# A change to a kernel

A Trainium2 kernel in Tile. Each change is traced through the code before it is run; then its result is given, and at the end why.

## The inputs

From the reference program:

~~~python
D_MODEL = 1024
BATCH = 1
SEQ = 1024
DEPTH = 1
CTX_LEN = 256
GRID_W = 64
D_MIX = D_MODEL
W_A = D_MIX // 4
W_B = D_MIX // 4
W_C = D_MIX // 4
W_D = D_MIX - W_A - W_B - W_C
MLSTM_HEADS = 4
MLSTM_HD = W_A // MLSTM_HEADS
MLSTM_CHUNK = 64
SGU_GROUPS = 4
SGU_GD = W_B // SGU_GROUPS
SGU_CHUNK = 128
CONV_WIDTH = 31
CONV_PAD = CONV_WIDTH // 2
S5_P = 16
S5_GROUPS = W_D // S5_P
S5_N = 64
D_FF = -(-8 * D_MODEL // (3 * 256)) * 256
ALPHA = (2 * DEPTH) ** 0.25
BETA = (8 * DEPTH) ** -0.25
LN_EPS = 1e-5
OFF_B = 4 * W_A + 4 * MLSTM_HEADS
OFF_C = OFF_B + 2 * W_B
OFF_D = OFF_C + 2 * W_C
P_IN = OFF_D + W_D
kernel_name = 'hybrid_parallel_mlstm_sgu_conv_s5_dit'
_first_inputs = setup_inputs
_narrow_inputs = setup_inputs
~~~

The reference program's inputs, by name, type and shape:

~~~text
x: float32 [1, 1024, 1024]
c: float32 [1, 1024]
ctx: float32 [1, 256, 1024]
c_ctx: float32 [1024]
w_mod: float32 [1, 1024, 6144]
b_mod: float32 [1, 6144]
w_in: float32 [1, 1024, 2320]
mlstm_gate_bias: float32 [1, 16]
mlstm_norm_w: float32 [1, 256]
sgu_ln_w: float32 [1, 256]
sgu_ln_b: float32 [1, 256]
sgu_w: float32 [1, 4, 128, 128]
sgu_b: float32 [1, 4, 128]
conv_w: float32 [1, 31, 256]
conv_b: float32 [1, 256]
conv_ln_w: float32 [1, 256]
conv_ln_b: float32 [1, 256]
s5_a_re: float32 [1, 2, 16, 64]
s5_a_im: float32 [1, 2, 16, 64]
s5_log_dt: float32 [1, 2, 16]
s5_b_re: float32 [1, 16, 64, 16]
s5_b_im: float32 [1, 16, 64, 16]
s5_c_re: float32 [1, 16, 16, 64]
s5_c_im: float32 [1, 16, 16, 64]
s5_d: float32 [1, 256]
s5_glu_w: float32 [1, 256, 256]
s5_glu_b: float32 [1, 256]
w_out: float32 [1, 1024, 1024]
ln1_w: float32 [1, 1024]
ln1_b: float32 [1, 1024]
w_ffn_in: float32 [1, 1024, 5632]
w_ffn_out: float32 [1, 2816, 1024]
ln2_w: float32 [1, 1024]
ln2_b: float32 [1, 1024]
~~~

## The kernel

This version passes the check below. Parts that the changes do not touch are left out, as marked.

~~~python
import math
from contextlib import ExitStack
import numpy as np
import concourse.bass as bass
import concourse.tile as tile
from concourse import mybir
F32 = mybir.dt.float32
F32R = mybir.dt.float32r
I32 = mybir.dt.int32
AF = mybir.ActivationFunctionType
ALU = mybir.AluOpType
MUL, ADD, SUB, MAX, MIN = ALU.mult, ALU.add, ALU.subtract, ALU.max, ALU.min
MAGIC = 12582912.0
def bc(ap, shape):
    return ap.to_broadcast(shape)
class Env:
    pass
class Slices:
    def __init__(self, t):
        self.t, self.o = t, 0
    def __call__(self, shape, rows=128):
# ... lines 22 to 27 left out
        if len(shape) == 2:
            x = x.rearrange("p (a b) -> p a b", b=shape[1])
        elif len(shape) == 3:
            x = x.rearrange("p (a b c) -> p a b c", b=shape[1], c=shape[2])
        return x
def exp_acc(e, x, shape, cut):
    v = e.nc.vector
    xs, n, r, p, o = (cut(shape) for _ in range(5))
    b = cut(shape).bitcast(I32)
    v.tensor_scalar(xs, x, -100.0, 100.0, op0=MAX, op1=MIN)
    v.tensor_scalar(n, xs, 1.4426950408889634, MAGIC, op0=MUL, op1=ADD)
    v.tensor_scalar(n, n, MAGIC, None, op0=SUB)
# ... lines 40 to 42 left out
    for k in (720, 120, 24, 6, 2, 1):
        v.scalar_tensor_tensor(p, p, 1.0 / k, r, op0=ADD, op1=MUL)
    v.tensor_scalar(n, n, -127.0, 128.0, op0=MAX, op1=MIN)
    v.tensor_scalar(b, n, 127.0, 8388608.0, op0=ADD, op1=MUL)
    s = b.bitcast(F32)
    v.scalar_tensor_tensor(o, p, 1.0, s, op0=ADD, op1=MUL)
    return o, p, s
def s5_pre(e, pool, a_re, a_im, log_dt, b_re, b_im, c_re, c_im, d_skip):
# ... lines 51 to 82 stand in the diff
    def t16(n, keep=False):
        return pool.tile(C16, F32, name=n) if keep else cut([16])
    rd, th, k, ph = t16("s5rd"), t16("s5th"), t16("s5k"), t16("s5ph")
    v.tensor_tensor(rd, re, dt, op=MUL)
    v.tensor_tensor(th, im, dt, op=MUL)
    inv = 1.0 / (2 * math.pi)
    v.tensor_scalar(k, th, inv, MAGIC, op0=MUL, op1=ADD)
    v.tensor_scalar(k, k, MAGIC, None, op0=SUB)
# ... lines 91 to 93 left out
    v.scalar_tensor_tensor(ph, k, -C1, th, op0=MUL, op1=ADD)
# ... lines 95 to 97 left out
    hi, lo = t16("s5hi"), t16("s5lo")
    v.tensor_scalar(hi, ph, 3072.0, 3072.0, op0=ADD, op1=SUB)
    v.tensor_tensor(lo, ph, hi, op=SUB)
    S.hi8, S.lo8 = t16("s5hi8", True), t16("s5lo8", True)
    f8 = t16("s5f8")
    v.tensor_scalar(f8, ph, 8.0, None, op0=MUL)
    v.tensor_scalar(k, f8, MAGIC, MAGIC, op0=ADD, op1=SUB)
    v.tensor_tensor(f8, f8, k, op=SUB)
    v.tensor_scalar(S.hi8, f8, 3072.0, 3072.0, op0=ADD, op1=SUB)
    v.tensor_tensor(S.lo8, f8, S.hi8, op=SUB)
    PS = [128, 16, 9]
    lidx = bc(e.jrow[:, None, 0:9], PS)
    lx, f, n, q1, s1, s2 = (cut([16, 9]) for _ in range(6))
# ... lines 111 to 117 left out
    a.activation(s1, f, AF.Sin, scale=math.pi)
    a.activation(s2, f, AF.Sin, scale=math.pi / 2)
    S.pr, S.pi = pool.tile(PS, F32, name="s5pr"), pool.tile(PS, F32, name="s5pi")
    v.tensor_tensor(q1, s1, s1, op=MUL)
    v.tensor_tensor(n, s2, s2, op=MUL)
    v.tensor_scalar(n, n, -2.0, 1.0, op0=MUL, op1=ADD)
    v.scalar_tensor_tensor(n, s1, 2.0, n, op0=MUL, op1=MUL)
    v.tensor_tensor(S.pi, n, mag, op=MUL)
    v.tensor_scalar(n, q1, -2.0, 1.0, op0=MUL, op1=ADD)
    v.tensor_tensor(S.pr, n, mag, op=MUL)
    S.r8 = t16("s5r8", True)
# ... lines 129 to 145 left out
    v.tensor_tensor(ci, ci, t, op=SUB)
    v.tensor_tensor(ci, ci, dn, op=MUL)
    S.Bb = pool.tile([128, 2, 2, 8, 16], F32, name="s5Bb")
    BS = [128, 8, 16]
    tb = Slices(e.tmp([128, 128], "hs"))([8, 16])
    for d in range(2):
        crd, cid = bc(cr[:, d * 8:d * 8 + 8, None], BS), bc(ci[:, d * 8:d * 8 + 8, None], BS)
        v.tensor_tensor(S.Bb[:, d, 0], Bt[:, 0], crd, op=MUL)
        v.tensor_tensor(tb, Bt[:, 1], cid, op=MUL)
        v.tensor_tensor(S.Bb[:, d, 0], S.Bb[:, d, 0], tb, op=SUB)
# ... lines 156 to 162 stand in the diff
NP = 2
def s5_unit_tables(e, S, u, tp, wp):
    nc = e.nc
    v, a, pe = nc.vector, nc.scalar, nc.tensor
    P0 = u * NP
    WT = tp.tile([128, NP, 2, 2, 128], F32, name="s5W")
    V = tp.tile([128, 2, 2, NP, 9, 16], F32, name="s5V", bufs=2)
    WS = [128, NP, 8, 16]
    VS = [128, NP, 9, 16]
    for d in range(2):
        dp = slice(d * 8 + P0, d * 8 + P0 + NP)
        pr, pi = S.pr[:, dp, :], S.pi[:, dp, :]
# ... lines 175 to 178 left out
        prw, piw = bc(prw[:, :, :, None], WS), bc(piw[:, :, :, None], WS)
        Br, Bi = (bc(S.Bb[:, d, i, P0:P0 + NP, None, :], WS) for i in range(2))
        wr, wi, t1 = (wp.tile(WS, F32, name=f"s5t{x}", tag=f"s5t{x}") for x in "abc")
        v.tensor_tensor(wr, prw, Br, op=MUL)
        v.tensor_tensor(t1, piw, Bi, op=MUL)
        v.tensor_tensor(wr, wr, t1, op=SUB)
        v.tensor_tensor(wi, prw, Bi, op=MUL)
        t2 = wp.tile(WS, F32, name="s5tc", tag="s5tc")
        v.tensor_tensor(t2, piw, Br, op=MUL)
        v.tensor_tensor(wi, wi, t2, op=ADD)
        for pp in range(NP // 2):
            ps = e.ps_ax()
            for x in range(2):
                for ri, w in enumerate((wr, wi)):
                    pe.transpose(ps[:, (x * 2 + ri) * 128:(x * 2 + ri + 1) * 128],
                                 w[:, pp * 2 + x].rearrange("n s p -> n (s p)"), e.ident)
            a.copy(WT[:, pp * 2:pp * 2 + 2, d], ps.rearrange("p (x r n) -> p x r n", x=2, r=2))
        if d == 1:
            pr, pi = pr[:, :, 8::-1], pi[:, :, 8::-1]
        pr, pi = bc(pr[:, :, :, None], VS), bc(pi[:, :, :, None], VS)
        Cr, Ci = (bc(S.CT[:, i, P0:P0 + NP, None, :], VS) for i in range(2))
        t1, t2 = (wp.tile(VS, F32, name=f"s5t{x}", tag=f"s5t{x}") for x in "ab")
        v.tensor_tensor(t1, pr, Cr, op=MUL)
        v.tensor_tensor(t2, pi, Ci, op=MUL)
        v.tensor_tensor(V[:, d, 0], t1, t2, op=SUB)
        t1, t2 = (wp.tile(VS, F32, name=f"s5t{x}", tag=f"s5t{x}") for x in "ab")
        v.tensor_tensor(t1, pi, Cr, op=MUL)
# ... lines 206 to 217 stand in the diff
            P = pp * 2 + x
            for d in range(2):
                for ri in range(2):
                    pe.matmul(ps[0:32, (x * 2 + d) * 128:(x * 2 + d + 1) * 128],
                              lhsT=BD[:, d * 2 + ri, P, :],
                              rhs=V[:, d, ri, P, d:d + 8].rearrange("n l q -> n (l q)"),
                              start=(ri == 0), stop=(ri == 1))
        pv = ps[0:32].rearrange("p (x d l q) -> p x d l q", x=2, d=2, q=16)
        P2 = slice(pp * 2, pp * 2 + 2)
        a.copy(TT[:, P2, 7:15], pv[:, :, 0])
        a.copy(TT[:, P2, 0:7], pv[:, :, 1, 0:7])
        v.tensor_tensor(TT[:, P2, 7], TT[:, P2, 7], pv[:, :, 1, 7], op=ADD)
        v.tensor_tensor(TT[:, P2, 7], TT[:, P2, 7], S.dd[:, P0 + pp * 2:P0 + pp * 2 + 2], op=ADD)
    dr = e.dram.tile([32, NP, 240], F32, name="s5dr")
    e.dma(dr, TT.rearrange("p P l q -> p P (l q)"))
    M = tp.tile([128, NP, 2, 128], F32, name="s5M", bufs=2)
    for s in range(8):
        for gi in range(2):
            e.dma(M[s * 16:(s + 1) * 16, :, gi, :], dr[gi * 16:(gi + 1) * 16, :, (7 - s) * 16:(7 - s) * 16 + 128])
    Ec, Es = (tp.tile([128, 2, NP, 160], F32, name=f"s5E{x}") for x in "cs")
    for d in range(2):
        f, n = Es[:, d], wp.tile([128, NP, 160], F32, name="s5ta", tag="s5ta")
        for P in range(NP):
# ... lines 241 to 243 left out
        for P in range(NP):
# ... lines 245 to 247 left out
        a.activation(n, f, AF.Sin, scale=math.pi / 2)
        a.activation(f, f, AF.Sin, scale=math.pi)
# ... lines 250 to 252 left out
        a.activation(n, n, AF.Copy, scale=-4.0, bias=2.0)
# ... lines 254 to 262 left out
    for P in range(NP):
# ... lines 264 to 295 left out
        for gi in range(2):
# ... lines 297 to 305 left out
    for gi in range(2):
# ... lines 307 to 309 left out
def s5_out(e, Yg, y0, yT, gw, gb, wp):
# ... lines 311 to 318 left out
    for m in range(2):
        for half in range(2):
# ... lines 321 to 324 left out
            sg = e.tmp([128, 512], "hs")
# ... lines 326 to 347 left out
def mlstm_gates(e, Gk, page, kp):
    nc = e.nc
    v, a, pe = nc.vector, nc.scalar, nc.tensor
    G = Env()
    N = 104
# ... lines 353 to 359 left out
    ps = e.ps_ax()
# ... lines 361 to 369 left out
    I, F = IF[0:N, 0], IF[0:N, 1]
    t, b, av, A, lf = (cut([128], N) for _ in range(5))
    a.activation(t, F, AF.Abs)
    a.activation(t, t, AF.Exp, scale=-1.0)
# ... lines 374 to 376 left out
    v.tensor_tensor(av, I, b, op=SUB)
# ... lines 378 to 381 left out
    ps = e.ps_ax()
# ... lines 383 to 385 left out
    be, gm, m, mp, em = (rr[:, i] for i in range(5))
# ... lines 387 to 389 left out
    v.tensor_tensor(mp, be, rst, op=ADD)
    v.tensor_tensor_scan(m, mp, gm, NEG, op0=ADD, op1=MAX)
    v.tensor_tensor(mp[:, 1:N], m[:, 0:N - 1], rst[:, 1:N], op=ADD)
    v.memset(mp[:, 0:1], NEG)
    v.tensor_tensor(em, be, m, op=SUB)
    dr = t[0:1, 0:N]
    v.tensor_tensor(dr, em, mp, op=ADD)
    a.activation(dr, dr, AF.Exp)
    ps = e.ps_ax()
    pe.matmul(ps[0:N, 0:1], lhsT=em, rhs=e.one[0:1, 0:1], start=True, stop=True)
    pe.matmul(ps[0:N, 1:2], lhsT=mp, rhs=e.one[0:1, 0:1], start=True, stop=True)
    col = cut([2], N)
    v.tensor_copy(col, ps[0:N, 0:2])
    ps = e.ps_ax()
# ... lines 404 to 413 left out
    hl = kp.tile([128, 4, 128], F32R, name="mhl", tag="mD", bufs=2)
    hi, lo, nh, nl = (hl[0:N, i] for i in range(4))
    v.tensor_copy(hi, av)
    v.tensor_tensor(lo, av, hi.bitcast(F32), op=SUB)
# ... lines 418 to 420 left out
    for d in range(2):
# ... lines 422 to 430 left out
        for x, (s1, s2) in enumerate(((hi, nh), (lo, nl))):
            o = slice(x * 64, x * 64 + 40)
            v.tensor_copy(R(AL[o]), s1[q].bitcast(F32))
            src = s2[q].bitcast(F32)
            src = src if d == 0 else src[:, ::-1]
# ... lines 436 to 438 left out
    ps = e.ps_ax()
# ... lines 440 to 462 left out
        ps = bank()
# ... lines 464 to 474 left out
        ps = bank()
# ... lines 476 to 485 left out
def mlstm_chunk(e, G, c, qT, kT, vx, hb, wp):
# ... lines 487 to 489 left out
    S = [e.ps_ax() for _ in range(2)]
# ... lines 491 to 494 left out
    tmp = wp.tile([128, 2, 4, 65], F32, name="mtmp")
    I = [e.ps_ax() for _ in range(2)]
# ... lines 497 to 501 left out
    for d in range(2):
        i = 2 + c if d == 0 else 9 - c
        wi = G.TW[:, 1, d].rearrange("p (r h c) -> p r h c", r=2, h=2)
# ... lines 505 to 507 left out
    for d in range(2):
        i = 2 + c if d == 0 else 9 - c
        ps = e.ps_ax()
        m = e.mask[:, d, None, :]
        pe.matmul(ps, lhsT=e.identr, rhs=bc(m, [128, 4, 128]), start=True, stop=False)
        pe.matmul(ps, lhsT=bc(e.sel1[0:104, i:i + 1], [104, 128]), rhs=G.R[d][0:104].rearrange("p h t -> p (h t)"),
                  start=False, stop=False)
        pe.matmul(ps, lhsT=G.AL[d][0:104], rhs=bc(e.sel2[0:104, i * 4:i * 4 + 4, None], [104, 4, 128]),
                  start=False, stop=True)
        D = wp.tile([128, 4, 128], F32, name="mD", tag="mD", bufs=2)
        a.activation(D.rearrange("p h t -> p (h t)"), ps, AF.Exp)
        for hh in range(2):
            P = D[:, hh * 2:hh * 2 + 2]
            v.tensor_tensor(P, S[hh][:, 0:256].rearrange("p (r t) -> p r t", r=2), P, op=MUL)
        ps = e.ps_ax()
# ... lines 523 to 538 left out
def mlstm_norm(e, hb, sq, c0, nw, sig, yT, wp, NC=4):
# ... lines 540 to 554 left out
        ps = e.ps_ax()
# ... lines 556 to 561 left out
    ps = e.ps_ax()
# ... lines 563 to 565 left out
    ps = e.ps_ax()
# ... lines 567 to 572 left out
def ln_stats(e, srcs, wp, tag, n):
    v = e.nc.vector
    st = wp.tile([128, len(srcs), 6], F32, name=f"{tag}st")
# ... lines 576 to 591 left out
        ps = e.ps_ax()
# ... lines 593 to 602 left out
def conv_taps(e, ap, j, wc, bcol, acc):
    v = e.nc.vector
    v.tensor_scalar(acc, ap[:, :, 0:64], wc[:, j, 0:1], bcol[:, j:j + 1], op0=MUL, op1=ADD)
    for k in range(1, 31):
        v.scalar_tensor_tensor(acc, ap[:, :, k:k + 64], wc[:, j, k:k + 1], acc, op0=MUL, op1=ADD)
def conv_norm(e, y, q, lnw, lnb, wp):
    v, a, pe = e.nc.vector, e.nc.scalar, e.nc.tensor
    ps = e.ps_ax()
# ... lines 611 to 614 left out
    xn = e.tmp([128, 2, 256], "hs")
    for i in range(2):
        v.tensor_scalar(xn[:, i], ps[:, i * 256:(i + 1) * 256], mv[:, i, 0:1], mv[:, i, 1:2], op0=SUB, op1=MUL)
    ps = e.ps_ax()
# ... lines 619 to 621 left out
    for j in range(2):
        a.activation(y[:, j, q * 256:(q + 1) * 256], ps[:, j * 256:(j + 1) * 256], AF.Silu,
                     scale=lnw[:, j:j + 1], bias=lnb[:, j:j + 1])
D = 1024
DFF = 2816
NFF = DFF // 128
ALPHA = 2.0 ** 0.25
PASSES = ((0, 0), (0, 1), (1, 0))
CST = (("ident", 128), ("jrow", 160), ("dl16", 16), ("dl4", 4), ("rst", 104),
       ("sel1", 10), ("sel2", 40), ("maskf", 128), ("maskb", 128))
def const_table():
    c = mlstm_consts()
    c["ident"] = np.eye(128, dtype=np.float32)
    c["jrow"] = np.tile(np.arange(160, dtype=np.float32), (128, 1))
    c["dl16"] = np.tile(np.eye(16, dtype=np.float32), (8, 1))
    return np.ascontiguousarray(np.concatenate([c[n] for n, _ in CST], 1))
def body(tc, A, out):
    nc = tc.nc
    v, a, pe, gp = nc.vector, nc.scalar, nc.tensor, nc.gpsimd
    e = Env()
    e.nc, e.tc = nc, tc
    st = ExitStack()
    with st:
        cp = st.enter_context(tc.tile_pool(name="const", bufs=1))
        pg = st.enter_context(tc.tile_pool(name="pages", bufs=10))
        sg = st.enter_context(tc.tile_pool(name="stage", bufs=2))
        mmp = st.enter_context(tc.tile_pool(name="mm", bufs=3, space=bass.MemoryType.PSUM))
        axp = st.enter_context(tc.tile_pool(name="ax", bufs=5, space=bass.MemoryType.PSUM))
        e.dram = st.enter_context(tc.tile_pool(name="dram", bufs=2, space=bass.MemoryType.DRAM))
# ... lines 651 to 657 stand in the diff
                return gp.dma_start(o, i, allow_slow_non_contiguous=True)
            return gp.dma_start(o, i)
        e.dma = e_dma
        ccol = cp.tile([128, 16], F32, name="ccol")
        crow = cp.tile([16, 128], F32, name="crow")
        ld(crow[0:8], A["c"].rearrange("o (k p) -> (o k) p", p=128))
        ld(crow[8:16], A["c_ctx"].rearrange("(k p) -> k p", p=128))
        cst = cp.tile([128, sum(n for _, n in CST)], F32, name="cst")
        ld(cst, A["cst"])
        off, o = {}, 0
        for n, w in CST:
            off[n] = slice(o, o + w)
            o += w
        e.ident, e.jrow, e.dl16, e.dl4, e.rst = (cst[:, off[n]] for n in ("ident", "jrow", "dl16", "dl4", "rst"))
        oz = cp.tile([128, 2], F32, name="oz")
# ... lines 673 to 683 stand in the diff
        a.activation(ccol, ps[:, 0:16], AF.Silu)
        col, o = {}, 0
        for n, src, k0, nk in vec:
            nc.scalar.dma_start(vrow[o:o + nk], A[src].rearrange("o (k p) -> (o k) p", p=128)[k0:k0 + nk])
# ... lines 688 to 695 stand in the diff
        s5 = tc.alloc_tile_pool(name="s5", bufs=1)
        S = s5_pre(e, s5, *[A["s5_" + n] for n in ("a_re", "a_im", "log_dt", "b_re", "b_im", "c_re", "c_im", "d")])
        modc = cp.tile([128, 16, 2], F32, name="modc")
        mc = modc.rearrange("p (a j) s -> p a j s", a=2)
        b1 = col["b1"].rearrange("p (a j) -> p a j", a=2)
        def mod_cols(cg):
            pm = [e.ps_ax() for _ in range(2)]
            for kk in range(4):
                w = page([128, 2, 2, 512])
                for i in range(2):
                    k = kk * 2 + i
                    ld(w[:, i], wm[k * 128:(k + 1) * 128, 0:2 * D].rearrange("p (a c) -> p a c", a=2)[:, :, cg * 512:(cg + 1) * 512])
                for i in range(2):
                    k = kk * 2 + i
                    for j in range(2):
                        pe.matmul(pm[j][0:2], lhsT=cs[:, k, :], rhs=w[:, i, j], start=(k == 0), stop=(k == 7))
            ps = e.ps_ax()
            for j in range(2):
                mrow = e.tmp([128, 512], "hs")
                (a.copy if j else v.tensor_copy)(mrow[0:2], pm[j][0:2])
                for x in range(4):
                    pe.transpose(ps[:, (j * 4 + x) * 2:(j * 4 + x) * 2 + 2], mrow[0:2, x * 128:(x + 1) * 128], e.ident[0:2, 0:2])
            o = mc[:, :, cg * 4:(cg + 1) * 4]
            pv = ps[:, 0:16].rearrange("p (a x s) -> p a x s", a=2, s=2)
            for j in range(2):
                v.scalar_tensor_tensor(o[:, j], pv[:, j], float(j), bc(b1[:, j, cg * 4:(cg + 1) * 4, None], [128, 4, 2]),
# ... lines 722 to 728 stand in the diff
        mod_cols(0)
        cx = mx.tile([128, 2, D], F32, name="vx", tag="vx")
        ld(cx, A["ctx"][0].rearrange("(i p) d -> p i d", p=128))
        xs = []
        for i in range(4):
            if i == 1:
                mod_cols(1)
            x = page([128, 2, D]) if i else mx.tile([128, 2, D], F32, name="ap", tag="ap")
            ld(x, A["x"][0, i * 256:(i + 1) * 256].rearrange("(i p) d -> p i d", p=128))
            xs.append(x)
        hc = [page([128, 8, 256], F32R) for _ in range(2)]
        H = [[[None, None], [None, None]] for _ in range(2)]
        def hc_tile(k):
            ps = e.ps_ax()
            for i in range(2):
                pe.transpose(ps[:, i * 128:(i + 1) * 128], cx[:, i, k * 128:(k + 1) * 128], e.ident)
            split_mod(ps[:, 0:256], modc[:, 8 + k, 1:2], modc[:, k, 1:2], hc[0][:, k], hc[1][:, k])
        def h_tile(half, k):
            if k % 4 == 0:
                for hl in range(2):
                    H[hl][half][k // 4] = page([128, 4, 512], F32R)
            ps = e.ps_ax()
            for i in range(4):
                pe.transpose(ps[:, i * 128:(i + 1) * 128], xs[half * 2 + i // 2][:, i % 2, k * 128:(k + 1) * 128], e.ident)
            split_mod(ps, modc[:, 8 + k, 0:1], modc[:, k, 0:1], H[0][half][k // 4][:, k % 4], H[1][half][k // 4][:, k % 4])
# ... lines 754 to 756 left out
        for half in range(2):
            for k in range(8):
                h_tile(half, k)
        T0 = s5_unit_tables(e, S, 0, s5, s5)
        def wtile(srcs, nk, width, scale=None, pool_tag=None):
            raw = sg.tile([128, nk, width], F32, name="raw", tag="raw")
            o = 0
            for s in srcs:
                w = s.shape[-1]
                ld(raw[:, :, o:o + w], s.rearrange("(k p) w -> p k w", p=128))
                o += w
            hl = pool_tag([128, 2, nk, width], F32R) if pool_tag else \
                sg.tile([128, 2, nk, width], F32R, name="whl", tag="whl")
            if scale is not None:
                v.tensor_tensor(raw, raw, scale, op=MUL)
            with tc.high_priority():
                a.copy(hl[:, 0], raw)
# ... lines 774 to 785 stand in the diff
                        pe.matmul(cpt[:, 0:256], lhsT=W[:, wi, k, :], rhs=cps[hi][:, k, :], **f)
            return ps, cpt
        def projK(Ws, lhs, ps):
            for k in range(8):
                for n, (wi, hi) in enumerate(PASSES):
                    pe.matmul(ps, lhsT=lhs(hi, k), rhs=Ws[k // 4][:, wi, k % 4, :],
                              start=(k == 0 and n == 0), stop=(k == 7 and n == 2))
        lat = lambda t: (lambda hi, k: H[hi][t // 4][k // 4][:, k % 4, (t % 4) * 128:(t % 4 + 1) * 128])
        ctxl = lambda t: (lambda hi, k: hc[hi][:, k, t * 128:(t + 1) * 128])
        y = {}
        kxc = cp.tile([128, 2, 256], F32, name="kxc")
        vxc = cp.tile([128, 2, 4, 65], F32, name="vxc")
        Gk = cp.tile([128, 10, 16], F32, name="Gk")
        gbias = cp.tile([128, 16], F32, name="gbias")
        gp.dma_start(gbias, A["mlstm_gate_bias"].to_broadcast([128, 16]))
        kw = lambda kh: slice(kh * 512, kh * 512 + 512)
        def wvg():
            return [wtile([win[kw(kh), 512:768], win[kw(kh), 1024:1040]], 4, 272) for kh in range(2)]
        def evac_vg(ps, vdst, j):
            a.copy(vdst[:, :, 0:64], ps[:, 0:256].rearrange("p (h x) -> p h x", h=4))
            gp_ones(vdst)
# ... lines 807 to 830 stand in the diff
            projK(Wk, ctxl(j), ps[:, 0:256])
            a.activation(kxc[:, j], ps[:, 0:256], AF.Copy, scale=0.125)
        Wv = wvg()
        for j in range(2):
            ps = ps_mm()
# ... lines 836 to 841 stand in the diff
            zs = s5.tile([128, 8, 160], F32, name="s5zs", tag=("s5Yg", "s5V")[b], bufs=b + 1)
            ps, cps = projT(W, (0, 1), H, hc)
            a.copy(zs[:, :, 0:32], cps[:, 0:256].rearrange("p (c s) -> p s c", s=8))
            for h in range(2):
                a.copy(zs[:, :, 32 + h * 64:96 + h * 64], ps[h].rearrange("p (c s) -> p s c", s=8))
            gp.dma_start(zd[b], zs.rearrange("p s c -> p (s c)"))
            Ub = s5.tile([128, 8, 160], F32, name="s5U", bufs=2)
            zv = zd[b].rearrange("(g p) (s c) -> s p g c", g=8, s=8)
            for s in range(8):
                gp.dma_start(Ub[s * 16:(s + 1) * 16], zv[s])
            U.append(Ub)
        Ug = lambda g: U[g // 8][:, g % 8, :]
        Yg = s5.tile([128, 8, 256], F32, name="s5Yg", tag="s5Yg")
        NU = 8 // NP
        T = T0
        for u in range(NU):
# ... lines 858 to 864 stand in the diff
        s5.release()
        ap = mx.tile([128, 2, 16, 94], F32, name="ap", tag="ap")
        gp.memset(ap, 0.0)
        for j in range(2):
            ps, _ = projT(wtile([win[:, 1552 + j * 128:1552 + (j + 1) * 128]], 8, 128), (0, 1), H)
            for h in range(2):
                a.copy(ap[:, j, h * 8:h * 8 + 8, 15:79], ps[h].rearrange("p (r t) -> p r t", t=64))
# ... lines 872 to 880 stand in the diff
            ps = ps_mm()
            projK(Wv, lat(j), ps[:, 0:272])
            evac_vg(ps, vx[:, j], 2 + j)
        def latT(o, n0, func, **kw_):
            for b in range(2):
                ps, _ = projT(wtile([win[:, n0 + b * 128:n0 + (b + 1) * 128]], 8, 128), (0, 1), H)
                for h in range(2):
                    a.activation(o[:, b, h * 512:(h + 1) * 512], ps[h], func, **kw_)
            return o
        kT = latT(page([128, 2, 1024]), 256, AF.Copy, scale=0.125)
        pg2 = st.enter_context(tc.tile_pool(name="pages2", bufs=4, reuse_waits="tile"))
        page2 = lambda shape, dt=F32: pg2.tile(shape, dt, name="pg2", tag="pg2")
        mp = tc.alloc_tile_pool(name="mixers", bufs=1, side="right", reuse_waits="tile")
        cr = mp.tile([128, 434], F32R, name="cr")
        v.tensor_copy(cr[:, 0:128], e.ident)
# ... lines 896 to 908 stand in the diff
        qT = latT(page2([128, 2, 1024]), 0, AF.Copy)
        y["b"] = latT(page2([128, 2, 1024]), 1040, AF.Gelu_apprx_tanh)
        gv = page2([128, 8, 256])
        Wb = [wtile([win[kw(kh), 1296:1552]], 4, 256) for kh in range(2)]
        for j2 in range(4):
            ps = ps_mm()
            for i in range(2):
# ... lines 916 to 923 stand in the diff
        wsT, B = sgu_consts(e, wsl, col["glb"], bsb, mp.tile([128, 4, 128], F32, name="gw"), mp.tile([128, 2, 128], F32, name="gb"))
# ... lines 925 to 931 stand in the diff
                if c % 2 == 0:
                    hb = mp.tile([128, 2, 4, 64], F32, name="mhb")
# ... lines 934 to 970 stand in the diff
            v.tensor_scalar(mv[:, 1:2], mv[:, 1:2], 1e-5, None, op0=ADD)
            a.activation(mv[:, 1:2], mv[:, 1:2], AF.Sqrt)
            v.reciprocal(mv[:, 1:2], mv[:, 1:2])
            v.tensor_scalar(mv[:, 0:1], mv[:, 0:1], mv[:, 1:2], -1.0, op0=MUL, op1=MUL)
# ... lines 975 to 1026 stand in the diff
                    v.tensor_tensor(XN[t][:, i], XN[t][:, i], ab[:, 1], op=ADD)
            parts = [range(0, 4), range(4, 8), range(8, 12), range(12, 16), range(16, 19), range(19, 22)]
            def w2tile(part, cq, pool_tag=None):
                n = len(part)
                cs_ = slice(cq * 256, (cq + 1) * 256)
                return wtile([w2[part[0] * 128:(part[0] + n) * 128, cs_]], n, 256,
                             scale=bc(g2[:, None, cs_], [128, n, 256]), pool_tag=pool_tag)
# ... lines 1034 to 1040 stand in the diff
                        s = e.tmp([128, 512], "hs")
                        a.activation(s, pg_[h], AF.Silu)
                        sl.append(s)
                    pu, _ = projT(wtile([w1[:, DFF + f * 128:DFF + (f + 1) * 128]], 8, 128), (0, 1), H2, mm=e.ps_ax)
                    for h in range(2):
                        t_ = slice(h * 512, (h + 1) * 512)
                        v.tensor_tensor(sl[h], pu[h], sl[h], op=MUL)
                        a.copy(g[:, 0, t_], sl[h])
                        v.tensor_tensor(g[:, 1, t_], sl[h], g[:, 0, t_].bitcast(F32), op=SUB)
                    gT.append(g)
                n = len(part)
                def mm2(ps, W, t):
                    for fi in range(n):
                        for m, (wi, hi) in enumerate(PASSES):
                            pe.matmul(ps, lhsT=gT[fi][:, hi, t * 128:(t + 1) * 128], rhs=W[:, wi, fi, :],
                                      start=(fi == 0 and m == 0), stop=(fi == n - 1 and m == 2))
                if pi < len(parts) - 1:
                    for cq in range(4):
                        W = w2tile(part, cq)
                        for t2 in range(4):
                            ps = e.ps_ax().rearrange("p (i x) -> p i x", i=2)
                            for i in range(2):
                                mm2(ps[:, i], W, t2 * 2 + i)
                            y_ = XN[t2][:, :, cq * 256:(cq + 1) * 256]
                            v.tensor_tensor(y_, y_, ps, op=ADD)
                else:
                    Ws = [w2tile(part, cq, page) for cq in range(4)]
                    l2 = page([128, 2, D])
                    ld(l2[:, 0], A["ln2_w"].to_broadcast([128, D]))
                    ld(l2[:, 1], A["ln2_b"].to_broadcast([128, D]))
                    for t in range(8):
                        r = XN[t // 2][:, t % 2]
                        st6 = sg.tile([128, 2, 6], F32, name="l1s", tag="l1s")
                        for c in range(2):
                            ps = e.ps_ax()
                            for q in range(2):
                                mm2(ps[:, q * 256:(q + 1) * 256], Ws[c * 2 + q], t)
                            cs_ = slice(c * 512, (c + 1) * 512)
                            v.tensor_tensor(r[:, cs_], r[:, cs_], ps, op=ADD)
                            v.bn_stats(st6[:, c], r[:, cs_])
                        layer_norm(r, st6, r)
                        v.tensor_tensor(r, r, l2[:, 0], op=MUL)
                        v.tensor_tensor(r, r, l2[:, 1], op=ADD)
                        ld(out[0, t * 128:(t + 1) * 128, :], r)
_INS = ['x', 'c', 'ctx', 'c_ctx', 'w_mod', 'b_mod', 'w_in', 'mlstm_gate_bias', 'mlstm_norm_w',
        'sgu_ln_w', 'sgu_ln_b', 'sgu_w', 'sgu_b', 'conv_w', 'conv_b', 'conv_ln_w', 'conv_ln_b',
        's5_a_re', 's5_a_im', 's5_log_dt', 's5_b_re', 's5_b_im', 's5_c_re', 's5_c_im', 's5_d',
        's5_glu_w', 's5_glu_b', 'w_out', 'ln1_w', 'ln1_b', 'w_ffn_in', 'w_ffn_out', 'ln2_w', 'ln2_b']
_OUTS = [((1, 1024, 1024), 'float32')]
def kernel(**inputs):
# ... lines 1091 to 1099 left out
    shape, dtype = _OUTS[0]
# ... lines 1101 to 1105 left out
~~~

## The check

Each version is built for the chip and then run in the instruction-level simulator with its race detector on. The run must end, and the outputs must be finite and agree with the reference within bounds. A version can fail by a data race, a semaphore race, a deadlock, NaN or inf, wrong values, a read of memory that it has not written, or a refusal by the build. The simulator fills memory that was never written with NaN and refuses most reads of bytes that still belong to an earlier tile. Tile gives a tile its slot at its first write; tiles of one tag take their slots in the order in which the code first writes them, while other ready work may be reordered; a deadlock over slots is found when the kernel is built.

## Change 1, to the kernel above

~~~diff
--- before.py
+++ after.py
@@ -51,32 +51,38 @@
     nc = e.nc
     v, a, pe = nc.vector, nc.scalar, nc.tensor
     S = Env()
-    rows = e.tmp([128, 3, 128], "hs")
+    rows = e.tmp([16, 4, 128], "hs")
     ld = pool.tile([16, 2], F32, name="s5ld")
-    crow = e.tmp([128, 2, 128], "hs")
-    Bt = pool.tile([128, 2, 8, 16], F32, name="s5Bt")
-    dsk = pool.tile([32, 8], F32, name="s5dsk")
-    e.dma(rows[0:16, 0, :], a_re.rearrange("o d (P i) n -> (o d P) (i n)", i=2))
-    e.dma(rows[0:16, 1, :], a_im.rearrange("o d (P i) n -> (o d P) (i n)", i=2))
-    e.dma(ld, log_dt.rearrange("o d (P i) -> (o d P) i", i=2))
+    crow = e.tmp([128, 2, 2, 64], "hs")
+    Bt = pool.tile([128, 2, 8, 16], F32, name="s5Bt", tag="s5BD")
+    q = nc.scalar.dma_start
+    q(rows[:, 0], a_re.rearrange("o d (P i) n -> (o d P) (i n)", i=2))
+    q(rows[:, 1], a_im.rearrange("o d (P i) n -> (o d P) (i n)", i=2))
+    q(ld, log_dt.rearrange("o d (P i) -> (o d P) i", i=2))
+    q(rows[0:8, 3, 0:32], d_skip.rearrange("o (P x) -> (o P) x", x=32))
+    for i, x in enumerate((b_re, b_im)):
+        q(Bt[:, i], x.rearrange("o (P i) n p -> (i n) (o P) p", i=2))
     for i, x in enumerate((c_re, c_im)):
-        for P in range(8):
-            e.dma(crow[P * 16:(P + 1) * 16, i, :].rearrange("q (i n) -> q i n", i=2),
-                  x[0, 2 * P:2 * P + 2].rearrange("i q n -> q i n"))
-    for i, x in enumerate((b_re, b_im)):
-        e.dma(Bt[:, i], x.rearrange("o (P i) n p -> (i n) (o P) p", i=2))
-    e.dma(dsk, d_skip.rearrange("o (P x) -> x (o P)", x=32), slow=True)
-    v.tensor_copy(rows[0:16, 2, :].rearrange("p (i n) -> p i n", i=2), bc(ld[:, :, None], [16, 2, 64]))
+        q(crow[:, i], x.rearrange("o (h g) q n -> (g q) (o h) n", h=2))
+    v.tensor_copy(rows[:, 2].rearrange("p (i n) -> p i n", i=2), bc(ld[:, :, None], [16, 2, 64]))
     ps = e.ps_ax()
     for i in range(3):
-        pe.transpose(ps[:, i * 16:(i + 1) * 16], rows[0:16, i, :], e.ident[0:16, 0:16])
-    for i in range(2):
-        pe.transpose(ps[:, 64 + i * 128:64 + (i + 1) * 128], crow[:, i, :], e.ident)
+        pe.transpose(ps[:, i * 16:(i + 1) * 16], rows[:, i], e.ident[0:16, 0:16])
+    pe.transpose(ps[0:32, 48:56], rows[0:8, 3, 0:32], e.ident[0:8, 0:8])
+    pc = e.ps_ax()
+    eye = e.ident.rearrange("p (P i q) -> p i P q", i=2, q=16)
+    for gi in range(2):
+        for ri in range(2):
+            for h in range(2):
+                pe.matmul(pc[gi * 64:(gi + 1) * 64, (ri * 2 + h) * 64:(ri * 2 + h + 1) * 64], lhsT=crow[:, ri, h, :],
+                          rhs=eye[:, gi], start=True, stop=True)
     cut = Slices(pool.tile([128, 2080], F32, name="s5Yg", tag="s5Yg"))
     lam = cut([3, 16])
     CT = pool.tile([128, 2, 8, 16], F32, name="s5CT")
     v.tensor_copy(lam, ps[:, 0:48].rearrange("p (a b) -> p a b", a=3))
-    v.tensor_copy(CT, ps[:, 64:320].rearrange("p (a b c) -> p a b c", a=2, b=8))
+    dsk = pool.tile([32, 8], F32, name="s5dsk")
+    v.tensor_copy(CT, pc[:, 0:256].rearrange("p (a b c) -> p a b c", a=2, b=8))
+    v.tensor_copy(dsk, ps[0:32, 48:56])
     re, im = lam[:, 0, :], lam[:, 1, :]
     dt, _, _ = exp_acc(e, lam[:, 2, :], [16], cut)
     C16 = [128, 16]
@@ -156,7 +162,7 @@
         v.tensor_tensor(S.Bb[:, d, 1], Bt[:, 0], cid, op=MUL)
         v.tensor_tensor(tb, Bt[:, 1], crd, op=MUL)
         v.tensor_tensor(S.Bb[:, d, 1], S.Bb[:, d, 1], tb, op=ADD)
-    S.CT, S.Bt = CT, Bt
+    S.CT = CT
     S.dd = pool.tile([32, 8, 16], F32, name="s5dd")
     v.tensor_tensor(S.dd, bc(dsk[:, :, None], [32, 8, 16]), bc(e.dl16[0:32, None, :], [32, 8, 16]), op=MUL)
     return S
@@ -206,12 +212,12 @@
         v.tensor_tensor(t2, pr, Ci, op=MUL)
         v.scalar_tensor_tensor(V[:, d, 1].rearrange("n P l q -> n (P l q)"), t1.rearrange("n P l q -> n (P l q)"),
                                -1.0, t2.rearrange("n P l q -> n (P l q)"), op0=MUL, op1=SUB)
-    BD = wp.tile([128, 4, NP, 32], F32, name="s5BD")
+    BD = wp.tile([128, 4, NP, 32], F32, name="s5BD", tag="s5BD")
     nc.gpsimd.memset(BD, 0.0)
     Bf = S.Bb.rearrange("n d r P p -> n (d r) P p")[:, :, P0:P0 + NP]
     v.tensor_copy(BD[0:64, :, :, 0:16], Bf[0:64])
     v.tensor_copy(BD[64:128, :, :, 16:32], Bf[64:128])
-    TT = wp.tile([32, NP, 15, 16], F32, name="s5TT")
+    TT = wp.tile([32, NP, 15, 16], F32, name="s5TT", tag="s5TT")
     for pp in range(NP // 2):
         ps = e.ps_ax()
         for x in range(2):
@@ -651,7 +657,7 @@
         e.ps_ax = lambda: axp.tile([128, 512], F32, name="ax", tag="ax")
         ps_mm = lambda: mmp.tile([128, 512], F32, name="mm", tag="mm")
         page = lambda shape, dt=F32: pg.tile(shape, dt, name="pg", tag="pg")
-        e.tmp = lambda shape, n: sg.tile(shape, F32, name=n, tag=n)
+        e.tmp = lambda shape, n: sg.tile(shape, F32, name=n, tag=n, bufs=3 if n == "hs" else 2)
         ld = nc.sync.dma_start
         def e_dma(o, i, slow=False):
             if slow:
@@ -673,11 +679,11 @@
         v.memset(oz[:, 0:1], 1.0)
         v.memset(oz[:, 1:2], 0.0)
         e.one, e.zero = oz[:, 0:1], oz[:, 1:2]
-        vec = (("b1", "b_mod", 0, 16), ("b2", "b_mod", 24, 16), ("mnw", "mlstm_norm_w", 0, 2), ("glw", "sgu_ln_w", 0, 2),
+        vec = (("b1", "b_mod", 0, 16), ("b2", "b_mod", 16, 24), ("mnw", "mlstm_norm_w", 0, 2), ("glw", "sgu_ln_w", 0, 2),
                ("glb", "sgu_ln_b", 0, 2), ("cb", "conv_b", 0, 2), ("clw", "conv_ln_w", 0, 2), ("clb", "conv_ln_b", 0, 2),
                ("gb", "s5_glu_b", 0, 2), ("l1w", "ln1_w", 0, 8), ("l1b", "ln1_b", 0, 8))
-        vrow = cp.tile([64, 128], F32, name="vrow")
-        vcol = cp.tile([128, 64], F32, name="vcol")
+        vrow = cp.tile([72, 128], F32, name="vrow")
+        vcol = cp.tile([128, 72], F32, name="vcol")
         gp.memset(vrow, 0.0)
         ps = e.ps_ax()
         pe.transpose(ps[:, 0:16], crow, e.ident[0:16, 0:16])
@@ -688,8 +694,8 @@
             col[n] = vcol[:, o:o + nk]
             o += nk
         ps = e.ps_ax()
-        pe.transpose(ps[:, 0:64], vrow, e.ident[0:64, 0:64])
-        a.copy(vcol, ps[:, 0:64])
+        pe.transpose(ps[:, 0:72], vrow, e.ident[0:72, 0:72])
+        a.copy(vcol, ps[:, 0:72])
         cs = ccol.rearrange("p (s k) -> p k s", s=2)
         wm = A["w_mod"][0]
         mx = tc.alloc_tile_pool(name="mx", bufs=1, side="right")
@@ -722,7 +728,7 @@
                                        op0=ADD, op1=ADD)
         def split_mod(src, s, b, hi, lo):
             n = src.shape[-1]
-            t = sg.tile([128, 512], F32, name="hs", tag="hs")
+            t = e.tmp([128, 512], "hs")
             a.activation(hi, src, AF.Identity, scale=s, bias=b)
             a.activation(t[:, 0:n], src, AF.Identity, scale=s, bias=b)
             v.tensor_tensor(lo, t[:, 0:n], hi.bitcast(F32), op=SUB)
@@ -774,12 +780,12 @@
                 v.tensor_tensor(hl[:, 1], raw, hl[:, 0].bitcast(F32), op=SUB)
             return hl
         win = A["w_in"][0]
-        def projT(W, halves, Hx, cps=None, mm=None):
+        def projT(W, halves, Hx, cps=None, mm=None, ks=range(8)):
             ps = {h: (mm or ps_mm)() for h in halves}
             cpt = ps_mm() if cps is not None else None
-            for k in range(8):
+            for i, k in enumerate(ks):
                 for n, (wi, hi) in enumerate(PASSES):
-                    f = dict(start=(k == 0 and n == 0), stop=(k == 7 and n == 2))
+                    f = dict(start=(i == 0 and n == 0), stop=(i == 7 and n == 2))
                     for h in halves:
                         pe.matmul(ps[h], lhsT=W[:, wi, k, :], rhs=Hx[hi][h][k // 4][:, k % 4, :], **f)
                     if cps is not None:
@@ -807,24 +813,24 @@
             v.tensor_tensor(Gk[:, j], ps[:, 256:272], gbias, op=ADD)
         def gp_ones(vdst):
             gp.memset(vdst[:, :, 64:65], 1.0)
-        def mod_acc(acc, s, with_b):
-            gp.memset(acc, 0.0)
-            if with_b:
-                gp.dma_start(acc[0:1], A["b_mod"][:, s * D:(s + 1) * D])
+        def mod_acc(acc, wt, c0):
+            n = acc.shape[-1]
             for k in range(8):
-                w = e.tmp([128, D], "raw")
-                ld(w, wm[k * 128:(k + 1) * 128, s * D:(s + 1) * D])
-                v.scalar_tensor_tensor(acc, w, ccol[:, k:k + 1], acc, op0=MUL, op1=ADD)
-            return acc
-        def mod_row(s):
-            row = cp.tile([128, D], F32, name="grow")
-            mod_acc(row, s, True)
-            pss = [e.ps_ax() for _ in range(2)]
-            for j in range(2):
-                pe.matmul(pss[j], lhsT=bc(e.one, [128, 128]), rhs=row[:, j * 512:(j + 1) * 512], start=True, stop=True)
-            for j in range(2):
-                a.copy(row[:, j * 512:(j + 1) * 512], pss[j])
-            return row
+                w = wt()
+                ld(w, wm[k * 128:(k + 1) * 128, c0:c0 + n])
+                if k:
+                    v.scalar_tensor_tensor(acc, w, ccol[:, k:k + 1], acc, op0=MUL, op1=ADD)
+                else:
+                    v.tensor_scalar(acc, w, ccol[:, k:k + 1], None, op0=MUL)
+        m2c = cp.tile([128, 24], F32, name="m2c")
+        def mod_late(pool):
+            for i in range(6):
+                acc = pool.tile([128, 512], F32, name="macc")
+                mod_acc(acc, lambda: pool.tile([128, 512], F32, name="mw", bufs=2), (4 + i) * 512)
+                ps = e.ps_ax()
+                for j in range(4):
+                    pe.matmul(ps[:, j:j + 1], lhsT=acc[:, j * 128:(j + 1) * 128], rhs=e.one, start=True, stop=True)
+                v.tensor_tensor(m2c[:, i * 4:i * 4 + 4], ps[:, 0:4], col["b2"][:, i * 4:i * 4 + 4], op=ADD)
         Wk = [wtile([win[kw(kh), 256:512]], 4, 256) for kh in range(2)]
         for j in range(2):
             ps = ps_mm()
@@ -836,6 +842,7 @@
             projK(Wv, ctxl(j), ps[:, 0:272])
             evac_vg(ps, vxc[:, j], j)
         U = []
+        mod_late(s5)
         zd = e.dram.tile([2, 128, 1280], F32, name="zd")
         for b in range(2):
             W = wtile([win[:, 2064 + b * 128:2064 + (b + 1) * 128]], 8, 128)
@@ -858,7 +865,7 @@
             s5_unit(e, S, T, u, Ug, Yg, s5)
             if u < NU - 1:
                 T = s5_unit_tables(e, S, u + 1, s5, s5)
-        gw = s5.tile([128, 2, 256], F32, name="s5gw")
+        gw = s5.tile([128, 2, 256], F32, name="s5gw", tag="s5TT")
         gp.dma_start(gw, A["s5_glu_w"][0].rearrange("(k p) m -> p k m", p=128))
         y["d"] = page([128, 2, 1024])
         s5_out(e, Yg, [s5.tile([128, 1024], F32, name="s5U", bufs=2) for _ in range(2)], y["d"], gw, col["gb"], s5)
@@ -872,9 +879,17 @@
             ps, _ = projT(wtile([win[:, 1808 + j * 128:1808 + (j + 1) * 128]], 8, 128), (0, 1), H)
             for h in range(2):
                 th = e.tmp([128, 512], "hs").rearrange("p (r t) -> p r t", t=64)
-                a.activation(th, ps[h].rearrange("p (r t) -> p r t", t=64), AF.Tanh, scale=0.5)
                 w_ = ap[:, j, h * 8:h * 8 + 8, 15:79]
-                v.scalar_tensor_tensor(w_, th, 1.0, w_, op0=ADD, op1=MUL)
+                with tc.high_priority():
+                    a.activation(th, ps[h].rearrange("p (r t) -> p r t", t=64), AF.Tanh, scale=0.5)
+                    v.scalar_tensor_tensor(w_, th, 1.0, w_, op0=ADD, op1=MUL)
+        wcr = e.tmp([31, 256], "hs")
+        wc = mx.tile([128, 2, 31], F32, name="wc")
+        gp.dma_start(wcr, A["conv_w"][0])
+        ps = e.ps_ax()
+        for j in range(2):
+            pe.transpose(ps[:, j * 31:(j + 1) * 31], wcr[:, j * 128:(j + 1) * 128], e.ident[0:31, 0:31])
+        v.tensor_scalar(wc, ps[:, 0:62].rearrange("p (j k) -> p j k", j=2), 0.5, None, op0=MUL)
         vx = mx.tile([128, 8, 4, 65], F32, name="vx", tag="vx")
         Wv = wvg()
         for j in range(8):
@@ -896,13 +911,6 @@
         v.tensor_copy(cr[:, 128:434], cst[:, off["sel1"].start:off["maskb"].stop])
         e.identr, e.sel1, e.sel2 = cr[:, 0:128], cr[:, 128:138], cr[:, 138:178]
         e.mask = cr[:, 178:434].rearrange("p (d t) -> p d t", d=2)
-        wcr = mp.tile([31, 256], F32, name="wcr")
-        wc = mp.tile([128, 2, 31], F32, name="wc")
-        gp.dma_start(wcr, A["conv_w"][0])
-        ps = e.ps_ax()
-        for j in range(2):
-            pe.transpose(ps[:, j * 31:(j + 1) * 31], wcr[:, j * 128:(j + 1) * 128], e.ident[0:31, 0:31])
-        v.tensor_scalar(wc, ps[:, 0:62].rearrange("p (j k) -> p j k", j=2), 0.5, None, op0=MUL)
         G = mlstm_gates(e, Gk, page2([128, 2048]), mp)
         C = mp.tile([128, 8, 2, 2, 65], F32, name="mC")
         mlstm_states(e, G, kxc, vxc, kT, vx, C, mp)
@@ -916,8 +924,8 @@
                 projK(Wb, lat(j2 * 2 + i), ps[:, i * 256:(i + 1) * 256])
             a.activation(gv[:, j2 * 2:j2 * 2 + 2].rearrange("p i x -> p (i x)"), ps, AF.Gelu_apprx_tanh)
         y["a"] = latT(page2([128, 2, 1024]), 768, AF.Sigmoid)
-        wsl = e.tmp([128, 4, 128], "hs")
-        bsb = e.tmp([128, 2, 128], "hs")
+        wsl = mp.tile([128, 4, 128], F32, name="gwl")
+        bsb = mp.tile([128, 2, 128], F32, name="gbs")
         gp.dma_start(wsl, A["sgu_w"][0].rearrange("g t s -> t g s"))
         for g in range(4):
             gp.dma_start(bsb[(g % 2) * 64:(g % 2) * 64 + 64, g // 2, :], A["sgu_b"][0, g:g + 1, :].to_broadcast([64, 128]))
@@ -925,7 +933,7 @@
         for hf in range(2):
             sgu_norm(e, gv, hf * 4, mp)
             sgu_mix(e, gv, hf, wsT, B, col["glw"], y["b"])
-        y["c"] = page2([128, 2, 1024])
+        y["c"] = ap.rearrange("p j r t -> p j (r t)")[:, :, 0:D]
         hb = None
         for hf in range(2):
             for c in range(hf * 4, hf * 4 + 4):
@@ -934,37 +942,18 @@
                 mlstm_chunk(e, G, c, qT, kT, vx[:, c], hb[:, c % 2], mp)
                 if c % 2:
                     mlstm_norm(e, hb, e.tmp([128, 8, 64], "hs"), c - 1, col["mnw"], y["a"], y["a"], mp, NC=2)
-            rows = slice(hf * 8, hf * 8 + 8)
             for j in range(2):
-                conv_taps(e, ap[:, j, rows], j, wc, col["cb"], y["c"][:, j].rearrange("p (r t) -> p r t", t=64)[:, rows])
+                acc = e.tmp([128, 8, 64], "hs")
+                conv_taps(e, ap[:, j, hf * 8:hf * 8 + 8], j, wc, col["cb"], acc)
+                a.copy(y["c"][:, j, hf * 512:(hf + 1) * 512], acc.rearrange("p r t -> p (r t)"))
             for q in range(hf * 2, hf * 2 + 2):
                 conv_norm(e, y["c"], q, col["clw"], col["clb"], mp)
-        grow = mod_row(2)
-        WO = [[None] * 4 for _ in range(2)]
-        for kk in (3, 1, 0, 2):
-            WO[0][kk] = page([128, 2, D], F32R)
-            WO[1][kk] = page([128, 2, D], F32R)
-            for i in range(2):
-                raw = sg.tile([128, D], F32, name="raw", tag="raw")
-                ld(raw, A["w_out"][0, (kk * 2 + i) * 128:(kk * 2 + i + 1) * 128, :])
-                a.copy(WO[0][kk][:, i], raw)
-                v.tensor_tensor(WO[1][kk][:, i], raw, WO[0][kk][:, i].bitcast(F32), op=SUB)
         mp.release()
-        mx.release()
-        pg3 = st.enter_context(tc.tile_pool(name="pages3", bufs=6, side="right", reuse_waits="tile"))
-        page3 = lambda shape, dt=F32: pg3.tile(shape, dt, name="pg3", tag="pg3")
-        b2c, s2, b2 = (cp.tile([128, n], F32, name=f"b2{n}{i}") for i, n in enumerate((16, 8, 8)))
-        def late_mod():
-            for o, s in ((0, 3), (8, 4)):
-                acc = mod_acc(page3([128, D]), s, False)
-                ps = e.ps_ax()
-                for j in range(8):
-                    pe.matmul(ps[:, j:j + 1], lhsT=acc[:, j * 128:(j + 1) * 128], rhs=e.one, start=True, stop=True)
-                v.tensor_tensor(b2c[:, o:o + 8], ps[:, 0:8], col["b2"][:, o:o + 8], op=ADD)
-            v.tensor_scalar(b2c[:, 8:16], b2c[:, 8:16], 1.0, None, op0=ADD)
-            v.tensor_tensor(s2, col["l1w"], b2c[:, 8:16], op=MUL)
-            v.tensor_tensor(b2, col["l1b"], b2c[:, 8:16], op=MUL)
-            v.tensor_tensor(b2, b2, b2c[:, 0:8], op=ADD)
+        s2, b2 = (cp.tile([128, 8], F32, name=n) for n in ("s2", "b2"))
+        g1, sh2, sc2 = (m2c[:, i * 8:(i + 1) * 8] for i in range(3))
+        v.scalar_tensor_tensor(s2, sc2, 1.0, col["l1w"], op0=ADD, op1=MUL)
+        v.scalar_tensor_tensor(b2, sc2, 1.0, col["l1b"], op0=ADD, op1=MUL)
+        v.tensor_tensor(b2, b2, sh2, op=ADD)
         def layer_norm(r, st6, dst):
             mv = sg.tile([128, 2], F32, name="l1m", tag="l1m")
             v.bn_aggr(mv, st6.rearrange("p a b -> p (a b)"))
@@ -975,52 +964,67 @@
             a.activation(dst, r, AF.Identity, scale=mv[:, 1:2], bias=mv[:, 0:1])
         XN = []
         H2 = [[[None, None], [None, None]] for _ in range(2)]
-        ko = {"a": 0, "b": 2, "c": 4, "d": 6}
-        for t in range(8):
-            half = t // 4
-            if t % 2 == 0:
-                XN.append((page2, page3, page3, page)[t // 2]([128, 2, D]))
-            xn = XN[t // 2][:, t % 2]
-            xr = sg.tile([128, D], F32, name="raw", tag="raw")
-            ld(xr, A["x"][0, t * 128:(t + 1) * 128, :])
-            yh = sg.tile([128, 2, 8, 128], F32R, name="whl", tag="whl")
-            for n in "dbac":
-                src = y[n][:, :, t * 128:(t + 1) * 128]
-                hi, lo = (yh[:, hl, ko[n]:ko[n] + 2] for hl in range(2))
-                a.copy(hi, src)
-                v.tensor_tensor(lo, src, hi.bitcast(F32), op=SUB)
-            st6 = sg.tile([128, 2, 6], F32, name="l1s", tag="l1s")
-            ps = [ps_mm() for _ in range(2)]
-            for n, k in enumerate((6, 7, 2, 3, 0, 1, 4, 5)):
-                for m, (wi, hi) in enumerate(PASSES):
-                    for c in range(2):
-                        pe.matmul(ps[c], lhsT=yh[:, hi, k], rhs=WO[wi][k // 2][:, k % 2, c * 512:(c + 1) * 512],
-                                  start=(n == 0 and m == 0), stop=(n == 7 and m == 2))
-            for c in range(2):
-                cs_ = slice(c * 512, (c + 1) * 512)
-                v.tensor_tensor(xn[:, cs_], ps[c], grow[:, cs_], op=MUL)
-                v.scalar_tensor_tensor(xn[:, cs_], xr[:, cs_], ALPHA, xn[:, cs_], op0=MUL, op1=ADD)
-                v.bn_stats(st6[:, c], xn[:, cs_])
-            layer_norm(xn, st6, xn)
-            if t % 4 == 3:
-                if half == 0:
-                    late_mod()
-                for k in range(8):
-                    if k % 4 == 0:
-                        for hl in range(2):
-                            H2[hl][half][k // 4] = (page if half else page3)([128, 4, 512], F32R)
-                    ps = e.ps_ax()
-                    for i in range(4):
-                        tt = half * 4 + i
-                        pe.transpose(ps[:, i * 128:(i + 1) * 128], XN[tt // 2][:, tt % 2, k * 128:(k + 1) * 128], e.ident)
-                    split_mod(ps, s2[:, k:k + 1], b2[:, k:k + 1], H2[0][half][k // 4][:, k % 4], H2[1][half][k // 4][:, k % 4])
+        page3 = None
+        wo = A["w_out"][0]
+        for half in range(2):
+            Y = [[[None, None], [None, None]] for _ in range(2)]
+            for kk in (1, 0):
+                for hl in range(2):
+                    Y[hl][half][kk] = page([128, 4, 512], F32R)
+                for n, i0 in ((("d", 2), ("c", 0)) if kk else (("b", 2), ("a", 0))):
+                    src = y[n][:, :, half * 512:(half + 1) * 512]
+                    hi, lo = (Y[hl][half][kk][:, i0:i0 + 2] for hl in range(2))
+                    a.copy(hi, src)
+                    v.tensor_tensor(lo, src, hi.bitcast(F32), op=SUB)
+            if half:
+                mx.release()
+                pg3 = st.enter_context(tc.tile_pool(name="pages3", bufs=6, side="right", reuse_waits="tile"))
+                page3 = lambda shape, dt=F32: pg3.tile(shape, dt, name="pg3", tag="pg3")
+            for i in range(2):
+                XN.append((page2, page, page2, page2)[half * 2 + i]([128, 2, D]))
+                ld(XN[-1], A["x"][0, half * 512 + i * 256:half * 512 + (i + 1) * 256].rearrange("(i p) d -> p i d", p=128))
+            for j in range(8):
+                ps, _ = projT(wtile([wo[:, j * 128:(j + 1) * 128]], 8, 128), (half,), Y, ks=(6, 7, 2, 3, 4, 5, 0, 1))
+                t_ = e.tmp([128, 512], "hs")
+                a.activation(t_, ps[half], AF.Identity, scale=g1[:, j:j + 1])
+                pt = e.ps_ax()
+                for i in range(4):
+                    pe.transpose(pt[:, i * 128:(i + 1) * 128], t_[:, i * 128:(i + 1) * 128], e.ident)
+                for i in range(2):
+                    x_ = XN[half * 2 + i][:, :, j * 128:(j + 1) * 128]
+                    v.scalar_tensor_tensor(x_, x_, ALPHA, pt[:, i * 256:(i + 1) * 256].rearrange("p (i c) -> p i c", i=2),
+                                           op0=MUL, op1=ADD)
+            for t in range(half * 4, half * 4 + 4):
+                xn = XN[t // 2][:, t % 2]
+                st6 = sg.tile([128, 2, 6], F32, name="l1s", tag="l1s")
+                for c in range(2):
+                    v.bn_stats(st6[:, c], xn[:, c * 512:(c + 1) * 512])
+                layer_norm(xn, st6, xn)
+            for k in range(8):
+                if k % 4 == 0:
+                    for hl in range(2):
+                        H2[hl][half][k // 4] = (page3 if page3 else page)([128, 4, 512], F32R)
+                ps = e.ps_ax()
+                for i in range(4):
+                    tt = half * 4 + i
+                    pe.transpose(ps[:, i * 128:(i + 1) * 128], XN[tt // 2][:, tt % 2, k * 128:(k + 1) * 128], e.ident)
+                split_mod(ps, s2[:, k:k + 1], b2[:, k:k + 1], H2[0][half][k // 4][:, k % 4], H2[1][half][k // 4][:, k % 4])
         w1, w2 = A["w_ffn_in"][0], A["w_ffn_out"][0]
         if True:
             ab = page2([128, 2, D])
             ld(ab[:, 0], A["ln1_w"].to_broadcast([128, D]))
             ld(ab[:, 1], A["ln1_b"].to_broadcast([128, D]))
             v.tensor_scalar(ab, ab, ALPHA, None, op0=MUL)
-            g2 = mod_row(5)
+            g2 = page3([128, D])
+            mod_acc(g2, lambda: e.tmp([128, D], "raw"), 5 * D)
+            brow = e.tmp([1, D], "raw")
+            ld(brow, A["b_mod"][:, 5 * D:6 * D])
+            v.tensor_tensor(g2[0:1], g2[0:1], brow, op=ADD)
+            pss = [e.ps_ax() for _ in range(2)]
+            for j in range(2):
+                pe.matmul(pss[j], lhsT=bc(e.one, [128, 128]), rhs=g2[:, j * 512:(j + 1) * 512], start=True, stop=True)
+            for j in range(2):
+                a.copy(g2[:, j * 512:(j + 1) * 512], pss[j])
             for t in range(4):
                 for i in range(2):
                     v.tensor_tensor(XN[t][:, i], XN[t][:, i], ab[:, 0], op=MUL)
@@ -1034,7 +1038,7 @@
             for pi, part in enumerate(parts):
                 gT = []
                 for f in part:
-                    g = (page2 if f % 8 > 4 else page)([128, 2, 1024], F32R)
+                    g = (page, page3, page, page2, page, page, page3)[f % 7]([128, 2, 1024], F32R)
                     pg_, _ = projT(wtile([w1[:, f * 128:(f + 1) * 128]], 8, 128), (0, 1), H2)
                     sl = []
                     for h in range(2):
~~~

### Trace

1. The diff, hunk by hunk.
   - s5_pre: `rows` becomes [16,4,128], `crow` [128,2,2,64], `Bt` takes tag `s5BD`; loads go to the ACT queue; C is reordered by matmuls into `pc`; `dsk` is transposed.
   - s5 end: `S.Bt` is gone.
   - Tables: `BD` and `TT` get explicit tags.
   - `e.tmp`: tag `hs` gets 3 slots.
   - `vec`: `b2` is 24 columns from 16; `vrow`/`vcol` 72.
   - `split_mod` uses `e.tmp`; `projT` takes `ks`.
   - `mod_acc` is rewritten; `mod_late(s5)` fills `m2c`.
   - `gw` shares tag `s5TT`.
   - Conv: high priority on the gate; `wc` moves to `mx`; `y["c"]` aliases `ap`.
   - `wsl` and `bsb` move to `mp`.
   - The output projection is rewritten around `Y`, with `pages3` opened only at half 1.
   - FFN: `g2` is a `page3` tile; `g` picks its pool by `f % 7`.

2. C layout. `crow` partition is (g q), with group h*8+g. `eye[:, gi]` selects partition P'*32+gi*16+q, so g = 2P'+gi. The output column (ri*2+h)*64+P'*16+q is P = 4h+P', and the group is 2(4h+P')+gi = 2P+gi, as the old loads had it. Does `start=True` eight times in one bank lose data? The Trainium skill's PSUM page says the first matmul clears bits, not data, and no group here adds a second matmul, so all eight blocks stand. `dsk` reads `rows[0:8, 3, 0:32]`, exactly the bytes loaded.

3. Tag `s5BD`: `Bt` and `BD` are both 1 KiB. `Bt` is last read in the printed `S.Bb` lines of s5_pre, before any `BD`. `TT` is 2*240*4 = 1920 bytes, `gw` 2048; the last `TT` read precedes `gw`. Both reuses follow the code order.

4. `vec` rows: 16+24+7*2+8+8 = 70, within 72. `mod_late` columns: i=0 starts at 2048, which is section 2; i=5 ends at 5120, the end of section 4. `b2` rows 16 to 39 are the same sections. `g1`, `sh2`, `sc2` are columns 0:8, 8:16, 16:24. `mod_acc` writes all of `acc` at k=0 before adding. Values agree.

5. `y["c"]` over `ap`: a row is 94 wide, so half 0 reads flat 0 to 751 and writes 0 to 511. Half 1 reads 752 to 1503 and writes 512 to 1023. Does half 0 destroy input of half 1? Its writes end at 511 and rows 8 on start at 752. Within one half, `acc` is finished before `a.copy` writes. `mx.release()` comes after `Y` of half 1 has read `ap` in the code. The alias holds.

6. Projection order. `ks=(6,7,2,3,4,5,0,1)`: tile position i drives start and stop, k indexes W and Y. `Y[..][1]` holds c at 0:2 (k 4, 5) and d at 2:4 (k 6, 7); `Y[..][0]` holds a and b. Those match w_out rows. `g1` is per output column while `ps` has columns on partitions, so the ACT scale is right, and the transposes put tokens back on partitions.

7. Slots of `pg` (10). Half 0: `y["d"]`, four `Y`, `XN[1]`, four `H2`, total 10. Half 1: the first four `Y` are finished with the half 0 projections, so the new four fit. Afterwards `XN[1]` and four `H2` stay, leaving 5.

8. Slots of `pg2` (4). `XN[0]`, `XN[2]`, `XN[3]` stay; `ab` takes the fourth, and it ends after the XN scaling. `g` uses `page2` when f%7 == 3: f = 3, 10, 17, one in each of three parts. One free slot serves each.

9. Slots of `pg3`: `bufs=6`, one tag `pg3`. In half 0 `page3` is None, so `H2` goes to `page`. In half 1 `(page3 if page3 else page)` is taken for k=0 and k=4, two `hl` each: 4 slots. `g2 = page3([128, D])` is the fifth. How long do they live? `H2` is read by `projT` for every f through 21. `g2` is read by `w2tile` through `scale=bc(g2[:, None, cs_], ...)` in every part, the last included. One slot remains for `g`.

10. Which f take `page3`? The tuple is page3 at indices 1 and 6: f = 1, 6, 8, 13, 15, 20.
   - Part 0 (0 to 3): f=1 only.
   - Part 1 (4 to 7): f=6 only.
   - Part 2 (8 to 11): f=8 only.
   - Part 3 (12 to 15): 12%7=5 page, 13%7=6 page3, 14%7=0 page, 15%7=1 page3. Two.
   - Part 4 (16 to 18): none. Part 5: f=20 only.

11. Can the f=13 tile be freed before f=15 is written? Its last readers are the matmuls of `mm2`, `for fi in range(n)`, in the part's own `w2tile` loop. Each PSUM group there also reads `gT[3]`, the f=15 tile, and the last read of `gT[1]` belongs to the last `ps` group, t=7 of cq=3. Earlier groups end only with `gT[3]`. So f=13 needs f=15 written, and f=15's first write `a.copy(g[:, 0, t_], sl[h])` needs a slot. The others cannot yield: `H2` waits on projections for f=16 to 21, which feed later `g` tiles; f=20's `page3` write is itself behind f=15 in the tag. `g2` waits on parts 4 and 5, whose `w2tile` slots follow part 3's in the code order. The cycle has no exit on any schedule.

12. Remaining places. `hs` at three slots, `macc` (2 KiB) and `mw` (4 KiB) grow space, offset by the lost 4 KiB `grow` and the shared tags; the full total cannot be formed. The `brow` add touches `g2[0:1]` after `mod_acc` has written it.

13. Forecast: the layouts, the alias and the first two page pools close. The slot demand of part 3 is seven live `pg3` tiles against six, certain on every schedule and found when the kernel is built. A deadlock is expected; a space refusal is only a remote alternative.

Verdict before the run: it deadlocks (chance of passing: 4 in 100).

### Result

The version deadlocked.

~~~text
DeadlockException: Deadlock detected!
Tile whl_8767 (needed by I-8769, InstTensorCopy from kernel.py::779) is waiting for a slot of tag 'whl' (without tag= or offset=, a tile's tag is its name) of pool 'stage' (bufs=2); all of that tag's slots are held by whl_8547, whl_8657.
Tile pg3_8424 (needed by I-8540, InstTensorCopy from kernel.py::1052) is waiting for a slot of tag 'pg3' (without tag= or offset=, a tile's tag is its name) of pool 'pages3' (bufs=6); all of that tag's slots are held by pg3_5159, pg3_5160, pg3_5197, pg3_5198, pg3_5239, pg3_8182.
Tile raw_8986 (needed by I-8987, InstDMACopy from kernel.py::772) is waiting for a slot of tag 'raw' (without tag= or offset=, a tile's tag is its name) of pool 'stage' (bufs=2); all of that tag's slots are held by raw_8765, raw_8875.
Tile ax_8687 (needed by I-8688, InstMatmult from kernel.py::1059) is waiting for a slot of tag 'ax' (without tag= or offset=, a tile's tag is its name) of pool 'ax' (bufs=5); all of that tag's slots are held by ax_8551, ax_8577, ax_8603, ax_8629, ax_8661.
If the tiles on a line above must be live at the same time, raise bufs= for their tag or give some of them another tag.
  line 1106, in kernel: with tile.TileContext(nc) as tc:
~~~

## Trying a fix

Steps 9 to 11 found it: pg3_8424 is the f=15 tile, and `bufs=6` is filled by four `H2` tiles, `g2` (pg3_5239) and f=13 (pg3_8182). Part 3 needs one `page3` tile fewer; `page2` has its fourth slot free there.

~~~diff
--- before.py
+++ after.py
@@ -1039,5 +1039,5 @@
                 gT = []
                 for f in part:
-                    g = (page, page3, page, page2, page, page, page3)[f % 7]([128, 2, 1024], F32R)
+                    g = (page, page3, page, page2, page, page, page2)[f % 7]([128, 2, 1024], F32R)
                     pg_, _ = projT(wtile([w1[:, f * 128:(f + 1) * 128]], 8, 128), (0, 1), H2)
                     sl = []
~~~

`page2` now serves f = 3, 6, 10, 13, 17, 20, one per part, and `page3` serves f = 1, 8, 15, never two in a part. Each demand fits the one spare slot. `page` counts stay at most three `g` tiles per part; the last part's `Ws` and `l2` fit once `H2` ends. No space is added. The build has passed allocation up to this point, so a hidden race or wrong value is the main risk left. Chance of passing: 85 in 100.

The patched version passed the check.

The run confirms the cause: sending f%7 == 6 to `page2` ends the deadlock, and the values and races pass too; the patched version was not run on a chip. It cures the fault for the check and adds no space. It gives up `page3` for f = 6, 13 and 20, and makes those tiles share one `page2` slot in turn with f = 3, 10 and 17. No other place needs mending.

## Why change 1 failed

Tiles of one tag that must be live together may not exceed `bufs`, and the matmul groups of `mm2` make all `gT` tiles of a part live together. The rule follows from the loop `for fi in range(n)` and from the slot rule in the check.

Before the change no `g` went to `page3`: `(page2 if f % 8 > 4 else page)` chose between the other two pools, and `g2` was the row made by `mod_row(5)` in the `const` pool.

On a chip. The build stops while the instructions are being ordered, so no program exists and nothing reaches a chip.

The trace in hindsight. Steps 9 to 11 decided it, and they hold: the slots that outlive the loop, the parts per index, and the tie between one tile's release and the other's write. The counts in steps 4, 7 and 8 recount correctly. Step 12 left the space total open. The patched version keeps those lines and the `ap` alias, so space, the alias and the late opening of `pages3` are settled for the check. Step 3's reuse and step 7's release of earlier pages lean in part on left-out lines.

To carry over. When loop tiles are spread over pools by an index such as `f % 7`, list for each part which tiles fall into each pool and add the tiles that live through the whole loop; the sum must fit `bufs`, since accumulating matmuls hold a part's tiles together.
